# A change to a kernel

A Trainium2 kernel in raw Bass. Each change is traced through the code before it is run; then its result is given, and at the end why.

## The inputs

From the reference program:

~~~python
D_MODEL = 1024
BATCH = 1
SEQ = 256
DEPTH = 2
DEC_BATCH = 1
DEC_SEQ = 32
PAST_LEN = 256
CHUNK = 64
Q_BLOCK = 128
N_A_LAYERS = DEPTH // 2
N_B_LAYERS = DEPTH - N_A_LAYERS
MLA_HEADS = 12
QK_NOPE_DIM = 64
QK_ROPE_DIM = 32
V_HEAD_DIM = 64
Q_LORA = 384
KV_LORA = 256
ROPE_BASE = 10000.0
DIFF_HEADS = 6
DIFF_DIM = 64
MEM_LEN = 256
MEM_HEADS = 4
MEM_DIM = 64
MEM_WIDTH = MEM_HEADS * MEM_DIM
MAIN_WIDTH = MLA_HEADS * V_HEAD_DIM
MIX_WIDTH = MAIN_WIDTH + MEM_WIDTH
A_IN = Q_LORA + KV_LORA + QK_ROPE_DIM + MEM_WIDTH
B_Q = DIFF_HEADS * 2 * DIFF_DIM
B_IN = B_Q + MEM_WIDTH
B_V = DIFF_HEADS * 2 * DIFF_DIM
NUM_BUCKETS = 32
MAX_DISTANCE = 128
N_EXPERTS = 16
N_GROUPS = 4
EXPERTS_PER_GROUP = N_EXPERTS // N_GROUPS
TOP_K = 2
D_EXPERT = 512
DN_ALPHA = (2 * DEPTH) ** 0.25
DN_BETA = (8 * DEPTH) ** -0.25
EPS = 1e-6
kernel_name = 'yoco_mla_diffattn_grouped_moe_stream_step'
~~~

The reference program's inputs, by name, type and shape:

~~~text
x_prompt: float32 [1, 256, 1024]
x_sample: float32 [1, 32, 1024]
cache_mla_ckv: float32 [1, 1, 256, 256]
cache_mla_kpe: float32 [1, 1, 256, 32]
cache_diff_k: float32 [1, 256, 6, 2, 64]
cache_diff_v: float32 [1, 256, 6, 128]
cache_mem_k: float32 [2, 1, 256, 4, 64]
cache_mem_v: float32 [2, 1, 256, 4, 64]
mem_prompt: float32 [1, 256, 1024]
w_in_a: float32 [1, 1024, 928]
q_norm_g: float32 [1, 384]
kv_norm_g: float32 [1, 256]
w_uq: float32 [1, 384, 1152]
w_ukv: float32 [1, 256, 1536]
w_in_b: float32 [1, 1024, 1024]
w_kv_shared: float32 [1024, 1536]
lambda_q1: float32 [1, 64]
lambda_k1: float32 [1, 64]
lambda_q2: float32 [1, 64]
lambda_k2: float32 [1, 64]
diff_norm_g: float32 [1, 128]
rel_bias: float32 [32, 6]
w_mem_kv: float32 [2, 1024, 512]
w_out: float32 [2, 1024, 1024]
ln1_g: float32 [2, 1024]
ln1_b: float32 [2, 1024]
ln2_g: float32 [2, 1024]
ln2_b: float32 [2, 1024]
router_w: float32 [1024, 16]
router_bias: float32 [16]
expert_w_gate: float32 [2, 16, 1024, 512]
expert_w_up: float32 [2, 16, 1024, 512]
expert_w_down: float32 [2, 16, 512, 1024]
~~~

## The kernel

This version passes the check below. Parts that the changes do not touch are left out, as marked.

~~~python
import math
from contextlib import ExitStack
import numpy as np
import concourse.bass as bass
from concourse import mybir
F32 = mybir.dt.float32
I32 = mybir.dt.int32
BF16 = mybir.dt.bfloat16
U32 = mybir.dt.uint32
ALU = mybir.AluOpType
ACT = mybir.ActivationFunctionType
AX = mybir.AxisListType
D = 1024
SEQ, DEC, PAST, MEM = 256, 32, 256, 256
NT = SEQ + DEC
NK = SEQ + PAST + DEC
DEPTH = 2
CHUNK = 64
P = 128
KC = D // P
# ... lines 21 to 24 left out
BQ = BH * 2 * BD
# ... lines 26 to 29 left out
NE, NG, EPG, FE = 16, 4, 4, 512
# ... lines 31 to 35 left out
ALPHA = (2 * DEPTH) ** 0.25
# ... lines 37 to 39 left out
TOKS = [(0, P), (P, P), (2 * P, DEC)]
# ... lines 41 to 86 left out
def encoder_step(nc, ins, outs):
    ctx = ExitStack()
    with ctx:
        def sem(name):
            return ctx.enter_context(nc.semaphore(name))
        ARENA = 52900
        arena = ctx.enter_context(nc.sbuf_tensor("arena", [P, ARENA], F32))
# ... lines 94 to 96 left out
            def cut(self, *dims):
                n = int(np.prod(dims))
                v = arena[:, self.at:self.at + n]
                self.at += n
                assert self.at <= self.end, (self.at, self.end)
                if len(dims) == 2:
                    v = v.rearrange("p (a b) -> p a b", a=dims[0])
                elif len(dims) == 3:
                    v = v.rearrange("p (a b c) -> p a b c", a=dims[0], b=dims[1])
                return v
        SLOT = 4096
        base = Region(0)
        ring = [base.cut(SLOT) for _ in range(6)]
        x_tok = base.cut(3, D)
        x_feat = base.cut(KC, NT)
        const = base.cut(CONST_W)
        router_w = base.cut(KC, NE)
        router_b = base.cut(NE)
        g_q = base.cut(QL // P)
        g_kv = base.cut(KVL)
        g_diff = base.cut(2 * BD)
        eps_col = base.cut(1)
        lam_rows = base.cut(4, BD)
        lam_s = base.cut(8)
        map_coef = base.cut(1)
# ... lines 122 to 127 stand in the diff
        gates = base.cut(2, 3)
        flag = ctx.enter_context(nc.sbuf_tensor("flag", [1, 1], I32))
        starts = ctx.enter_context(nc.sbuf_tensor("starts", [1, PASSES * NE], I32))
        out_row = ctx.enter_context(nc.sbuf_tensor("out_row", [P, 2 * 3], U32))
# ... lines 132 to 134 left out
        ident, ones, tri = cst("ident"), cst("ones"), cst("tri")
        Z = base.at
# ... lines 137 to 139 left out
        ln_par = Region(Z + 3 * D).cut(2, D)
# ... lines 141 to 194 left out
        r_exp = zr.cut(48)
# ... lines 196 to 210 left out
        counts = zr.cut(64)
# ... lines 212 to 227 left out
        presets = sem("presets"); r_cleared = sem("r_cleared")
        w_in = {n: sem("w_" + n) for n in ("mem0", "mem1", "ina", "uq", "ukv", "out0", "kvs", "inb", "out1")}
        gu_in = [sem(f"gu_in{j}") for j in range(2)]
        dn_in = [sem(f"dn_in{j}") for j in range(2)]
        proj_ready = sem("proj_ready")
        evac = {"a": sem("evac_act"), "v": sem("evac_dve")}
        act_own = sem("act_own"); dve_own = sem("dve_own"); pool_own = sem("pool_own")
        kv_done = sem("kv_done")
        kpe_ready = sem("kpe_ready"); kpe_spread = sem("kpe_spread")
        cq_ready = sem("cq_ready"); kv_root = sem("kv_root")
        q_ready = sem("q_ready")
        scores_ready = sem("scores_ready"); stats_ready = sem("stats_ready"); exp_done = sem("exp_done")
        probs_ready = sem("probs_ready"); pt_ready = sem("pt_ready"); pt_copied = sem("pt_copied")
# ... lines 241 to 247 stand in the diff
        packed = [sem(f"packed{j}") for j in range(2)]
        xg_ready = [sem(f"xg_ready{j}") for j in range(2)]
        gu_ready = [sem(f"gu_ready{j}") for j in range(2)]
        sig_ready = [sem(f"sig_ready{j}") for j in range(2)]
# ... lines 252 to 254 left out
        y_ready = [sem(f"y_ready{j}") for j in range(2)]
# ... lines 256 to 258 left out
        back_in = [sem(f"back_in{t}") for t in range(3)]
        OV = ("ov_w", "ov_pk", "ov_xg", "ov_gu", "ov_sig", "ov_h", "ov_ht", "ov_htc", "ov_y", "ov_yc", "ov_st", "ov_dve")
        ov = [{n: sem(f"{n}_{l}") for n in OV} for l in range(DEPTH)]
        out_mem = sem("out_mem"); out_kv = sem("out_kv"); out_dk = sem("out_dk"); out_y = sem("out_y")
        RING0, RING = 5, 3
        stages = [
            ("bias", "v"), ("memx", "av" * 2), ("memkv", "av" * 2), ("x0", "vavav"), ("memt0", "av"),
# ... lines 266 to 275 stand in the diff
            job0[name] = len(order)
            order += who
        def emptied(n):
            return evac[order[n]], order[:n + 1].count(order[n])
        def ring_bank(n):
            return bank[RING0 + n % RING]
        def mine(name, who):
            a = job0[name]
            s = dict(stages)[name]
            return [(k, a + k) for k in range(len(s)) if s[k] == who]
        def job_end(name):
            return job0[name] + len(dict(stages)[name])
# ... lines 288 to 297 left out
        T_LAG, O_LAG = 2, 3
        w_mem = [ring[l][:, :].rearrange("p (k f) -> p k f", k=KC) for l in range(2)]
        w_ina = [ring[2 + i][:, 0:4 * A_IN].rearrange("p (k f) -> p k f", k=4) for i in range(2)]
# ... lines 301 to 308 stand in the diff
        def wait_if(eng, s, value):
            if not isinstance(value, int) or value > 0:
                eng.wait_ge(s, value)
        class Own:
            def __init__(self, eng, own):
                self.eng, self.own, self.n, self.last = eng, own, {}, None
            def __call__(self, ins, s=None):
                s = self.own if s is None else s
                self.n[s.name] = self.n.get(s.name, 0) + 1
                ins.then_inc(s, 1)
                self.last = (s, self.n[s.name])
            def settle(self):
                self.eng.wait_ge(*self.last)
        @block.sync
        def _(sp):
            sp.dma_start(x_tok[:, 0:2, :], ins["x_prompt"][0].rearrange("(t p) d -> p t d", p=P)).then_inc(x_in, 16)
            sp.wait_ge(x_cleared, 1)
            sp.dma_start(x_tok[0:DEC, 2, :], ins["x_sample"][0]).then_inc(x_in, 16)
            for l in range(2):
                sp.dma_start(w_mem[l], ins["w_mem_kv"][l].rearrange("(p k) f -> p k f", k=KC)).then_inc(w_in[f"mem{l}"], 16)
            ina = ins["w_in_a"][0].rearrange("(p k) f -> p k f", k=KC)
            for i in range(2):
                sp.dma_start(w_ina[i], ina[:, 4 * i:4 * i + 4, :]).then_inc(w_in["ina"], 16)
            sp.dma_start(w_ukv, ins["w_ukv"][0].rearrange("(k p) f -> p k f", p=P)).then_inc(w_in["ukv"], 16)
            sp.dma_start(w_uq, ins["w_uq"][0].rearrange("(k p) f -> p k f", p=P)).then_inc(w_in["uq"], 16)
            for n in range(job0["memkv"] + 2, job0["memkv"] + 4):
                sp.wait_ge(*emptied(n))
# ... lines 336 to 340 left out
            for o, c, w in (("ckv", 0, KVL), ("kpe", KVL, ROPE)):
                sp.dma_start(outs[f"new_mla_{o}_prompt"][0, 0].rearrange("(t p) f -> p t f", p=P),
                             ckv_new[:, 0:2, c:c + w]).then_inc(out_kv, 16)
                sp.dma_start(outs[f"new_mla_{o}_sample"][0, 0], ckv_new[0:DEC, 2, c:c + w]).then_inc(out_kv, 16)
            def half_loads(name, src, after):
                sp.wait_ge(proj_ready, job_end(after))
                v = src.rearrange("(p k) f -> p k f", k=KC)
                for i in range(2):
                    sp.dma_start(w_out[i], v[:, 4 * i:4 * i + 4, :]).then_inc(w_in[name], 16)
            def load_up(l, e, j, s):
                for u, name in enumerate(("expert_w_gate", "expert_w_up")):
                    src = ins[name][l][bass.ds(e, 1)].rearrange("o (p k) f -> (o p) k f", k=KC)
                    sp.dma_start(gu[j][:, u], src).then_inc(s, 16)
            def load_down(l, e, j, s):
                src = ins["expert_w_down"][l].rearrange("e (h p c) n -> e p h c n", h=2, c=2)
                for h in range(2):
                    sp.dma_start(dn[j][:, h], src[bass.ds(e, 1), :, h].rearrange("o p c n -> (o p) c n")).then_inc(s, 16)
            def experts(l, before_up0, before_down, before_up1):
                sp.wait_ge(proj_ready, job_end(before_up0))
                load_up(l, 0, 0, gu_in[0])
                sp.wait_ge(proj_ready, job_end(before_down))
                load_down(l, 0, 0, dn_in[0])
                load_down(l, 1, 1, dn_in[1])
                sp.wait_ge(proj_ready, job_end(before_up1))
                load_up(l, 1, 1, gu_in[1])
                with sp.Fori(1, NE // 2) as i:
                    for j in range(2):
                        sp.wait_ge(gu_ready[j], i + 8 * l)
# ... lines 369 to 374 stand in the diff
                with sp.If(more > 0):
                    load_up(l, 0, 0, ov[l]["ov_w"])
                    load_down(l, 0, 0, ov[l]["ov_w"])
                    with sp.Fori(1, NE) as e:
                        sp.wait_ge(ov[l]["ov_y"], (PASSES - 1) * e)
# ... lines 380 to 395 stand in the diff
            sp.wait_ge(out_mem, 64)
            for dst, src in ((mem_raw1[:, 0], outs["new_mem_k_prompt"][1, 0]), (mem_v1, outs["new_mem_v_prompt"][1, 0]),
                             (mem_raw1[:, 1], ins["cache_mem_k"][1, 0]), (smem_v1, ins["cache_mem_v"][1, 0])):
                sp.dma_start(dst, src.rearrange("(t p) h d -> p t (h d)", p=P)).then_inc(mem1_in, 16)
# ... lines 400 to 403 left out
                v = flat[heads, a:a + P * (BIAS_W - 1)].rearrange("h (q w) -> q h w", w=BIAS_W - 1)
                return v[0:rows, :, 0:cols]
            sp.dma_start(bias_p[:, :, 0:P], skewed(0, slice(0, BH), P, P)).then_inc(bias_p_in, 16)
# ... lines 407 to 424 stand in the diff
        def _(pe):
            mm, tr = nc.tensor.matmul, nc.tensor.transpose
            job = [0]
            def fill(name=None):
                n = job[0]
                if name:
                    assert job0[name] == n, (name, n, job0[name])
                if n >= RING:
                    pe.wait_ge(*emptied(n - RING))
# ... lines 434 to 448 stand in the diff
                    kind, h = steps[l][n]
                    if n >= 3:
                        pe.wait_ge(exp_done, s0 + n - 2)
# ... lines 452 to 454 left out
                    if kind == "mp":
                        r = slice(64 * (h % 2), 64 * (h % 2) + 64)
                        for qt in range(2):
                            last = mm(b[:, 256 * qt:256 * qt + 256], q[r, h // 2, P * qt:P * qt + P],
# ... lines 459 to 540 left out
                for n in range(NS[l] + O_LAG):
# ... lines 542 to 544 left out
                    if l == 1 and n == 5:
                        for k in range(RING):
                            pe.wait_ge(*emptied(job[0] - 1 - k))
# ... lines 548 to 553 left out
            def keys_queries(g):
                if g == 0:
                    pe.wait_ge(cq_ready, 1)
                for hh in range(4):
                    h = 4 * g + hh
                    for n in range(2):
# ... lines 560 to 563 left out
                        last.then_inc(proj_ready, 1)
                for hh in range(4):
# ... lines 566 to 570 left out
                    last.then_inc(proj_ready, 1)
                    pe.wait_ge(*emptied(job[0] - 1))
                    b = fill()
                    mm(b[NOPE:QKD, 0:NT], cst("rot", slice(NOPE, QKD)), q_feat[NOPE:QKD, hh, :], start=True, stop=True,
                       tile_position=(64, 64)).then_inc(proj_ready, 1)
            def project_out(l):
                pe.wait_ge(w_in[f"out{l}"], 32)
                for t, (a, n) in enumerate(TOKS[:2]):
                    for c in range(2):
                        b = fill(f"out{l}" if (t, c) == (0, 0) else None)
                        if (t, c) == (0, 0):
                            pe.wait_ge(*emptied(job0[f"out{l}"] - 1))
                            pe.wait_ge(*emptied(job0[f"out{l}"] - 2))
                        for k in range(KC):
# ... lines 585 to 591 stand in the diff
                                  w_out[k // 4][:, k % 4, D // 4 * c:D // 4 * (c + 1)],
# ... lines 593 to 606 stand in the diff
                    for u in range(t):
                        mm(b[0:n, NE * t:NE * (t + 1)], ones[:, 0:n], sel_any[:, NE * u:NE * (u + 1)],
                           start=u == 0, stop=False)
                    mm(b[0:n, NE * t:NE * (t + 1)], tri[0:n, 0:n], sel_any[0:n, NE * t:NE * (t + 1)],
                       start=t == 0, stop=True)
                for t, (a, n) in enumerate(TOKS):
                    last = mm(b[:, 3 * NE:4 * NE], ones[0:n, :], sel_any[0:n, NE * t:NE * (t + 1)],
                              start=t == 0, stop=t == 2)
                last.then_inc(proj_ready, 1)
# ... lines 616 to 641 left out
            def experts(l):
# ... lines 643 to 645 left out
                def up(i, j):
                    pe.wait_ge(gu_in[j], 32 * i + 256 * l + 32)
                    pe.wait_ge(xg_ready[j], i + 8 * l + 1)
                    expert_up(j).then_inc(gu_ready[j], 1)
                def down(i, j):
# ... lines 651 to 656 left out
                    expert_down(j).then_inc(y_ready[j], 1)
# ... lines 658 to 694 left out
            mm(b[0:BH, 0:BIAS_W], rel_tab[0:32, :], onehot[0:32, :], start=True, stop=True).then_inc(proj_ready, 1)
            pe.wait_ge(mem_in_s, 16)
            for t in range(2):
                for k0 in (0, 4):
# ... lines 699 to 701 left out
                    last.then_inc(proj_ready, 1)
            for l in range(2):
                pe.wait_ge(w_in[f"mem{l}"], 16)
                for t in range(2):
                    b = fill("memkv" if (l, t) == (0, 0) else None)
                    if (l, t) == (0, 0):
                        pe.wait_ge(*emptied(job0["memkv"] - 1))
                        pe.wait_ge(*emptied(job0["memkv"] - 2))
# ... lines 710 to 712 left out
                    last.then_inc(proj_ready, 1)
            pe.wait_ge(x_in, 32)
            to_features("x0", x_tok, None, 0)
            pe.wait_ge(*emptied(job0["memkv"] + 1))
            pe.wait_ge(*emptied(job0["memkv"]))
            pe.wait_ge(smem_in, 32)
            for s, src in enumerate((mem_k0[:, 0], smem_k0)):
# ... lines 720 to 723 left out
                last.then_inc(proj_ready, 1)
            pe.wait_ge(w_in["ina"], 32)
            pe.wait_ge(*emptied(job0["x0"] + 4))
            pe.wait_ge(*emptied(job0["x0"] + 3))
            for t, (a, n) in enumerate(TOKS):
# ... lines 729 to 732 left out
                last.then_inc(proj_ready, 1)
            for name, c0, cn in (("cq", 0, 3), ("qm", QL + KVL + ROPE, 2)):
                for c in range(cn):
# ... lines 736 to 739 left out
                    last.then_inc(proj_ready, 1)
            b = fill("cqss")
            pe.wait_ge(*emptied(job0["cq"] + 2))
            for c in range(3):
                last = mm(b[:, 0:NT], ones, cq_sq[:, c, :], start=c == 0, stop=c == 2)
            last.then_inc(proj_ready, 1)
# ... lines 746 to 748 left out
            for c in range(2):
# ... lines 750 to 752 left out
                last.then_inc(proj_ready, 1)
# ... lines 754 to 756 left out
            last.then_inc(proj_ready, 1)
# ... lines 758 to 761 left out
            last.then_inc(proj_ready, 1)
            b = fill()
            mm(b[NOPE:QKD, 0:DEC], ckv_new[0:DEC, 2, KVL:KVL + ROPE], ident[0:DEC, 0:DEC], start=True, stop=True,
               tile_position=(0, 64)).then_inc(proj_ready, 1)
            pe.wait_ge(w_in["ukv"], 16)
            pe.wait_ge(*emptied(job0["ckvt"] + 2))
            pe.wait_ge(*emptied(job0["ckvt"] + 1))
            for i, (a, n) in enumerate(KEYS):
                for c in range(2):
                    b = fill("v0" if (i, c) == (0, 0) else None)
                    for k in range(2):
                        wv = w_ukv[:, k, :].rearrange("p (h f) -> p h f", f=P)[:, 6 * c:6 * c + 6, NOPE:P]
                        last = mm(b[0:n, 0:384].rearrange("p (h f) -> p h f", f=VD), ckv_feat[:, k, a:a + n], wv,
                                  start=k == 0, stop=k == 1)
                    last.then_inc(proj_ready, 1)
            pe.wait_ge(w_in["uq"], 16)
# ... lines 778 to 784 stand in the diff
            pe.wait_ge(w_in["kvs"], 48)
            for t, (a, n) in enumerate(TOKS[:2]):
                for c in range(3):
                    b = fill("kvs" if (t, c) == (0, 0) else None)
                    if (t, c) == (0, 0):
                        pe.wait_ge(*emptied(job0["kvs"] - 1))
                        pe.wait_ge(*emptied(job0["kvs"] - 2))
                    for k in range(KC):
                        last = mm(b[0:n, :], x_feat[:, k, a:a + n], w_kvs[c][:, k, :], start=k == 0, stop=k == KC - 1)
                    last.then_inc(proj_ready, 1)
            b = fill()
# ... lines 796 to 801 left out
            last.then_inc(proj_ready, 1)
            pe.wait_ge(w_in["inb"], 32)
            for c in range(8):
# ... lines 805 to 808 left out
                last.then_inc(proj_ready, 1)
            pe.wait_ge(diff_in, 32)
            for h in range(BH):
                b = fill("kt1" if h == 0 else None)
                if h == 0:
                    for n in (job0["kvs"] + 4, job0["kvs"] + 6):
                        pe.wait_ge(*emptied(n))
                for i, (src, t) in enumerate(((k_new, 0), (k_new, 1), (k_past, 0), (k_past, 1))):
                    last = tr(b[:, P * i:P * i + P], src[:, t, P * h:P * h + P], ident)
                last.then_inc(proj_ready, 1)
            b = fill()
            for h in range(BH):
                last = tr(b[:, DEC * h:DEC * h + DEC], k_new[0:DEC, 2, P * h:P * h + P], ident[0:DEC, 0:DEC])
            last.then_inc(proj_ready, 1)
            pe.wait_ge(mem1_in, 64)
            for s in range(2):
                b = fill("memt1" if s == 0 else None)
                for c in range(2):
                    for t in range(2):
                        last = tr(b[:, MEM * c + P * t:MEM * c + P * t + P], mem_raw1[:, s, t, P * c:P * c + P], ident)
                last.then_inc(proj_ready, 1)
            for n in range(job0["memt1"] - 2, job0["memt1"] + 2):
                pe.wait_ge(*emptied(n))
# ... lines 832 to 838 stand in the diff
        def _(ac):
            own = Own(ac, act_own)
            f = nc.scalar.activation
            def jobs(name):
                for k, n in mine(name, "a"):
                    ac.wait_ge(proj_ready, n + 1)
                    yield k, ring_bank(n)
            def out_of(ins):
                own(ins, evac["a"])
            ac.dma_start(const, ins["constants"]).then_inc(const_in, 16)
            ac.dma_start(rel_tab[0:32, :], ins["rel_bias"]).then_inc(bias_in, 16)
            ac.dma_start(onehot[0:32, :], ins["bucket_onehot"]).then_inc(bias_in, 16)
            ac.dma_start(mem_in, ins["mem_prompt"][0].rearrange("(t p) d -> p t d", p=P)).then_inc(mem_in_s, 16)
            ac.dma_start(smem_k0, ins["cache_mem_k"][0, 0].rearrange("(t p) h d -> p t (h d)", p=P)).then_inc(smem_in, 16)
            ac.dma_start(smem_v, ins["cache_mem_v"][0, 0].rearrange("(t p) h d -> p t (h d)", p=P)).then_inc(smem_in, 16)
            ac.dma_start(router_w, ins["router_w"].rearrange("(p k) e -> p k e", k=KC)).then_inc(small_in, 16)
            ac.dma_start(router_b, ins["router_bias"].partition_broadcast(P)).then_inc(small_in, 16)
            with nc.allow_non_contiguous_dma(reason="384 gains onto partitions"):
                ac.dma_start(g_q, ins["q_norm_g"][0].rearrange("(c p) -> p c", p=P)).then_inc(small_in, 16)
            ac.dma_start(g_kv, ins["kv_norm_g"][0].partition_broadcast(P)).then_inc(small_in, 16)
            ac.dma_start(g_diff, ins["diff_norm_g"][0].partition_broadcast(P)).then_inc(small_in, 16)
            for i, name in enumerate(("lambda_q1", "lambda_k1", "lambda_q2", "lambda_k2")):
                ac.dma_start(lam_rows[:, i, :], ins[name][0].partition_broadcast(P)).then_inc(lam_in, 16)
            def copies(name, dst):
                for k, b in jobs(name):
                    d, s = dst(k, b)
                    out_of(nc.scalar.copy(d, s))
            def feat_dst(k, b):
                if k == 4:
                    return (x_feat[:, :, SEQ:NT], b[:, 0:KC * DEC].rearrange("p (k n) -> p k n", n=DEC))
                t, k0 = k // 2, 4 * (k % 2)
                return x_feat[:, k0:k0 + 4, P * t:P * t + P], b[:, :].rearrange("p (k n) -> p k n", n=P)
# ... lines 871 to 896 left out
            def attention(l):
                s0 = sum(NS[:l])
                def exps(n):
# ... lines 900 to 911 left out
                    elif kind == "dp":
                        for m in range(2):
                            for i, (a, z) in enumerate(SEGS[kind]):
                                c = 2 * i + m
                                last = f(prob1[:, n % 2, m, a:z], prob1[:, n % 2, m, a:z], ACT.Exp,
                                         bias=neg_max[:, n % 3, c:c + 1], accum_out=row_sum[:, n % 3, c:c + 1])
                                if (m, i) != (1, 1):
                                    own(last)
                    else:
                        nk = MEM if kind == "ms" else NSK
                        src = p[:, 0:nk] if kind == "ds" else b[:, 0:nk]
# ... lines 923 to 942 left out
            def keys_queries(g):
                for k, b in jobs(f"kq{g}"):
                    hh = k // 2 % 4
                    if k < 8:
# ... lines 947 to 955 stand in the diff
                return nc.scalar.copy(xg[:, j].rearrange("p k n -> p (k n)"), bank[5 + j][:, :])
            def experts(l):
                def take(i, j):
                    ac.wait_ge(packed[j], i + 8 * l + 1)
                    fill_xg(j).then_inc(xg_ready[j], 1)
                def gate(i, j):
                    ac.wait_ge(gu_ready[j], i + 8 * l + 1)
                    act_expert(j).then_inc(sig_ready[j], 1)
                def store(i, j):
                    at = i + 8 * l
                    wait_if(ac, y_stored[j], 32 * i + 256 * l)
                    ac.wait_ge(y_ready[j], at + 1)
# ... lines 968 to 990 left out
                with ac.If(more > 0):
# ... lines 992 to 994 left out
                    with ac.Fori(0, NE) as e:
                        with ac.Fori(0, PASSES - 1) as q:
# ... lines 997 to 1004 left out
                            for c in range(2):
                                ac.dma_start(y_dram[bass.ds(CAP * e + ROWS * q + ROWS, CAP), 512 * c:512 * c + 512],
                                             y_out[64 * c:64 * c + 64, 0, :]).then_inc(o["ov_st"], 16)
# ... lines 1008 to 1015 stand in the diff
                    out_of(f(r_exp[0:DEC, 2 * NE:3 * NE], b[0:DEC, 2 * NE:3 * NE], ACT.Exp, scale=-1.0))
                for t in range(3):
                    own(nc.scalar.copy(x_part[:, 0, t, :], x_tok[:, t, :]), part_ready)
                for t in range(3):
# ... lines 1020 to 1026 stand in the diff
            def kvs_dst(k, b):
                t, c = k // 3, k % 3
                n = TOKS[t][1]
                kt = (0, 1, 4)[t]
# ... lines 1031 to 1033 left out
            for k, b in jobs("kvs"):
# ... lines 1035 to 1050 left out
        def _(ve):
            own = Own(ve, dve_own)
            V = nc.vector
            tt, ts, stt, red = V.tensor_tensor, V.tensor_scalar, V.scalar_tensor_tensor, V.tensor_reduce
            def step(ins, s=None):
                own(ins, s)
                own.settle()
            def jobs(name):
                for k, n in mine(name, "v"):
                    ve.wait_ge(proj_ready, n + 1)
                    yield k, ring_bank(n)
            def out_of(ins):
                own(ins, evac["v"])
            def copies(name, dst):
                for k, b in jobs(name):
                    d, s = dst(k, b)
                    out_of(V.tensor_copy(d, s))
            def feat_dst(k, b):
                if k == 4:
                    return (x_feat[:, :, SEQ:NT], b[:, 0:KC * DEC].rearrange("p (k n) -> p k n", n=DEC))
                t, k0 = k // 2, 4 * (k % 2)
                return x_feat[:, k0:k0 + 4, P * t:P * t + P], b[:, :].rearrange("p (k n) -> p k n", n=P)
# ... lines 1073 to 1079 left out
            ve.wait_ge(evac["a"], order[:job0["memkv"] + 3].count("a"))
# ... lines 1081 to 1084 left out
            ve.wait_ge(lam_in, 64)
# ... lines 1086 to 1090 left out
            ve.wait_ge(small_in, 80)
            ve.wait_ge(kv_root, 1)
# ... lines 1093 to 1104 left out
            ve.wait_ge(*emptied(job0["cqss"]))
# ... lines 1106 to 1138 left out
            def attention(l):
                s0 = sum(NS[:l])
                def stats(n):
                    kind, h = steps[l][n]
                    ve.wait_ge(scores_ready, s0 + n + 1)
# ... lines 1144 to 1151 left out
                    elif kind == "dp":
                        if s0 + n >= 2:
                            ve.wait_ge(pt_ready, s0 + n - 1)
# ... lines 1155 to 1159 left out
                    elif kind == "ds":
                        if s0 + n >= 2:
                            ve.wait_ge(pt_ready, s0 + n - 1)
# ... lines 1163 to 1168 left out
                def post(n):
                    kind, h = steps[l][n]
                    own.settle()
                    ve.wait_ge(exp_done, s0 + n + 1)
# ... lines 1173 to 1193 left out
                def outputs(n):
                    kind, h = steps[l][n]
                    ve.wait_ge(o_ready, s0 + n + 1)
# ... lines 1197 to 1204 left out
                    else:
                        c = MAIN if kind == "ms" else 256 * h
                        own(V.tensor_copy(mix[0:DEC, 2, c:c + 256], b[0:DEC, 0:256]), o_copied)
                if l == 0:
                    ve.wait_ge(out_mem, 64)
                for n in range(NS[l] + O_LAG):
                    if l == 0 and n < NS[0] and n >= 5 and (n - 5) % 5 == 0:
                        if n == 5:
                            ve.wait_ge(kpe_spread, 1)
                        keys_queries((n - 5) // 5)
                    if n < NS[l]:
                        stats(n)
                    if 1 <= n <= NS[l]:
# ... lines 1218 to 1237 stand in the diff
                step(ts(score, r_exp, 1.0, None, ALU.add))
                step(V.reciprocal(score, score))
                step(tt(biased.rearrange("p (t e) -> p t e", e=NE), score.rearrange("p (t e) -> p t e", e=NE),
                        router_b.unsqueeze(1).broadcast_to([P, 3, NE]), ALU.add))
                def ranks(src, n, g, e, out):
                    v = src.rearrange("p (g e) -> p g e", e=4)
                    other, self_ = (v.unsqueeze(2).broadcast_to([P, n, 4, 4]), v.unsqueeze(3).broadcast_to([P, n, 4, 4]))
                    g4, e4 = (z.rearrange("p (g i j) -> p g i j", i=4, j=4) for z in (g, e))
                    own(tt(g4, other, self_, ALU.is_gt))
                    step(tt(e4, other, self_, ALU.is_equal))
# ... lines 1248 to 1298 left out
            def hidden(j, s, n, signal):
                ts(act[:, j, :], act[:, j, :], 1.0, None, ALU.add).then_inc(s, 1)
                ve.wait_ge(s, n + 1)
                V.reciprocal(act[:, j, :], act[:, j, :]).then_inc(s, 1)
                ve.wait_ge(s, n + 2)
                tt(act[:, j, :], act[:, j, :], bank[j][:, 0:256], ALU.mult).then_inc(s, 1)
                ve.wait_ge(s, n + 3)
                tt(hid[:, j, :], act[:, j, :], bank[j][:, 256:512], ALU.mult).then_inc(signal, 1)
            def hidden_t(j, signal):
                V.tensor_copy(hid_t[:, j].rearrange("p c n -> p (c n)"), bank[2][:, 0:256]).then_inc(signal, 1)
            def experts(l):
                def form(i, j):
                    ve.wait_ge(sig_ready[j], i + 8 * l + 1)
                    hidden(j, dve_moe, 6 * i + 3 * j + 48 * l, h_ready[j])
                def turned(i, j):
                    ve.wait_ge(ht_ready[j], i + 8 * l + 1)
                    hidden_t(j, ht_copied[j])
                def pair(i, last=False):
                    turned(i, 0)
                    form(i, 1)
                    turned(i, 1)
                    if not last:
                        form(i + 1, 0)
                form(0, 0)
                pair(0)
                with ve.Fori(1, NE // 2 - 1) as i:
                    pair(i)
                pair(NE // 2 - 1, last=True)
                ve.wait_ge(starts_ready, l + 1)
                more = ve.value_load(flag[0:1, 0:1], min_val=0, max_val=1)
                with ve.If(more > 0):
                    o = ov[l]
                    with ve.Fori(0, NE) as e:
                        with ve.Fori(0, PASSES - 1) as q:
                            n = (PASSES - 1) * e + q
                            ve.wait_ge(o["ov_sig"], n + 1)
                            hidden(0, o["ov_dve"], 3 * (PASSES - 1) * e + 3 * q, o["ov_h"])
                            ve.wait_ge(o["ov_ht"], n + 1)
# ... lines 1337 to 1366 stand in the diff
            after_attention(0)
            copies("x2", feat_dst)
            for k, b in jobs("kvs"):
                if k == 6:
                    for c in range(3):
                        for j in range(4):
                            at = 4 * P * c + P * j
                            dst = k_new[0:DEC, 2, at:at + P] if at < BQ else v_all[0:DEC, 4, at - BQ:at - BQ + P]
                            own(V.tensor_copy(dst, b[DEC * j:DEC * (j + 1), P * c:P * (c + 1)]),
                                evac["v"] if (c, j) == (2, 3) else None)
                    continue
# ... lines 1378 to 1395 left out
            ve.wait_ge(bias_p_in, 96)
            for c in (CHUNK, 384 - CHUNK):
                step(V.memset(bias_p[0:CHUNK, :, c:c + CHUNK], MASKED))
            ve.wait_ge(out_dk, 64)
# ... lines 1400 to 1406 left out
            ve.wait_ge(ss_root, 1)
# ... lines 1408 to 1415 left out
        def _(po):
# ... lines 1417 to 1421 left out
            for c, w, name in ((0, KVL, "ckv"), (KVL, ROPE, "kpe")):
                po.dma_start(ckv_past[:, :, c:c + w],
                             ins["cache_mla_" + name][0, 0].rearrange("(t p) f -> p t f", p=P)).then_inc(cache_in, 16)
            po.wait_ge(*emptied(job0["bias"]))
            po.dma_start(bias_dram, bias_row[0:BH, :].unsqueeze(1).broadcast_to([BH, BIAS_ROWS, BIAS_W])).then_inc(bias_out, 16)
            po.wait_ge(*emptied(job0["kpet"] + 1))
# ... lines 1428 to 1432 left out
            def ln_load(g, b, l):
                for i, name in enumerate((g, b)):
                    po.dma_start(ln_par[:, i, :], ins[name][l].partition_broadcast(P)).then_inc(ln_in, 16)
            def layer(l):
# ... lines 1437 to 1440 left out
                po.wait_ge(ln_done, 6 * l + 3)
# ... lines 1442 to 1469 left out
_OUTS = [("y_prompt", (1, SEQ, D)), ("y_sample", (1, DEC, D)),
# ... lines 1471 to 1475 left out
def kernel(**inputs):
# ... lines 1477 to 1481 left out
    arrays.update(constants=constants, bucket_onehot=onehot)
    arrays = {f"in_{name}": a for name, a in arrays.items()}
    ins = {name[3:]: nc.dram_tensor(name, a.shape, mybir.dt.from_np(a.dtype), kind="ExternalInput").ap()
           for name, a in arrays.items()}
    outs = {name: nc.dram_tensor(f"out_{name}", shape, F32, kind="ExternalOutput").ap() for name, shape in _OUTS}
# ... lines 1487 to 1489 left out
~~~

## The check

Each version is built for the chip and then run in the instruction-level simulator with its race detector on. The run must end, and the outputs must be finite and agree with the reference within bounds. A version can fail by a data race, a semaphore race, a deadlock, NaN or inf, wrong values, a read of memory that it has not written, or a refusal by the build. The simulator fills memory that was never written with NaN and refuses most reads of bytes that still belong to an earlier tile.

## Change 1, to the kernel above

~~~diff
--- before.py
+++ after.py
@@ -122,6 +122,7 @@
         bn = base.cut(3, 12)
         mean_var = base.cut(3, 2)
         rstd = base.cut(3, 1)
+        shift = base.cut(3, 1)
         neg_max = base.cut(3, 4)
         row_sum = base.cut(3, 4)
         row_inv = base.cut(3, 4)
@@ -241,7 +242,8 @@
         o_ready = sem("o_ready"); o_copied = sem("o_copied")
         lam_sum = sem("lam_sum"); lam_exp = sem("lam_exp")
         ss_ready = sem("ss_ready"); ss_root = sem("ss_root"); mix_ready = sem("mix_ready")
-        var_ready = sem("var_ready"); var_root = sem("var_root"); ln_done = sem("ln_done")
+        var_ready = sem("var_ready"); var_root = sem("var_root")
+        scale_ready = sem("scale_ready"); normed = sem("normed"); ln_done = sem("ln_done")
         r_expd = sem("r_expd"); sel_ready = sem("sel_ready")
         pick_ready = sem("pick_ready"); starts_ready = sem("starts_ready")
         part_ready = sem("part_ready"); rest_ready = sem("rest_ready")
@@ -266,10 +268,10 @@
             ("ckv", "aaa"), ("cq", "aaa"), ("qm", "av"), ("cqss", "a"), ("ckvt", "vav"), ("kpet", "vv"),
             ("v0", "av" * 5),
             ("kq0", "av" * 4 + "av" * 4), ("kq1", "av" * 4 + "av" * 4), ("kq2", "av" * 4 + "av" * 4),
-            ("mixt0", "avava"), ("out0", "v" * 5), ("x1", "avava"), ("logit0", "a"), ("rank0", "v"),
+            ("mixt0", "avava"), ("out0", "vvvv"), ("xa0", "av"), ("outs0", "v"), ("xb0", "av"), ("xc0", "a"), ("logit0", "a"), ("rank0", "v"),
             ("x2", "avava"),
             ("kvs", "av" * 3 + "v"), ("qd", "av" * 4), ("kt1", "vavavav"), ("memt1", "av"),
-            ("mixt1", "avava"), ("out1", "v" * 5), ("x3", "avava"), ("logit1", "a"), ("rank1", "v"),
+            ("mixt1", "avava"), ("out1", "vvvv"), ("xa1", "av"), ("outs1", "v"), ("xb1", "av"), ("xc1", "a"), ("logit1", "a"), ("rank1", "v"),
         ]
         job0, order = {}, ""
         for name, who in stages:
@@ -301,8 +303,8 @@
         w_uq = ring[4][:, 0:3 * AH * QKD].rearrange("p (k f) -> p k f", k=3)
         w_ukv = ring[5][:, 0:2 * AH * 128].rearrange("p (k f) -> p k f", k=2)
         w_out = [ring[2 + i][:, :].rearrange("p (k f) -> p k f", k=4) for i in range(2)]
-        w_kvs = [ring[i][:, :].rearrange("p (k f) -> p k f", k=KC) for i in (0, 1, 4)]
-        w_inb = w_out
+        w_kvs = [ring[i][:, :].rearrange("p (k f) -> p k f", k=KC) for i in (2, 3, 5)]
+        w_inb = [ring[i][:, :].rearrange("p (k f) -> p k f", k=4) for i in (0, 1)]
         gu = [arena[:, 2 * j * SLOT:2 * (j + 1) * SLOT].rearrange("p (u k f) -> p u k f", u=2, k=KC) for j in range(2)]
         dn = [ring[4 + j][:, :].rearrange("p (h c n) -> p h c n", h=2, c=2) for j in range(2)]
         block = ctx.enter_context(nc.Block())
@@ -369,6 +371,9 @@
                         load_up(l, 2 * i + j, j, gu_in[j])
                         sp.wait_ge(y_ready[j], i + 8 * l)
                         load_down(l, 2 * i + j, j, dn_in[j])
+                if l == 0:
+                    sp.wait_ge(gu_ready[1], 8)
+                    load_kvs(0)
                 sp.wait_ge(starts_ready, l + 1)
                 more = sp.value_load(flag[0:1, 0:1], min_val=0, max_val=1)
                 sp.wait_ge(y_ready[0], 8 * (l + 1))
@@ -380,16 +385,19 @@
                         load_up(l, e, 0, ov[l]["ov_w"])
                         load_down(l, e, 0, ov[l]["ov_w"])
                     sp.wait_ge(ov[l]["ov_y"], (PASSES - 1) * NE)
+            def load_kvs(c):
+                kvs = ins["w_kv_shared"].rearrange("(p k) f -> p k f", k=KC)
+                sp.dma_start(w_kvs[c], kvs[:, :, 512 * c:512 * (c + 1)]).then_inc(w_in["kvs"], 16)
             half_loads("out0", ins["w_out"][0], "qm")
-            experts(0, "memkv", "kq2", "out0")
-            kvs = ins["w_kv_shared"].rearrange("(p k) f -> p k f", k=KC)
-            for c in range(3):
-                sp.dma_start(w_kvs[c], kvs[:, :, 512 * c:512 * (c + 1)]).then_inc(w_in["kvs"], 16)
-            sp.wait_ge(gu_ready[1], 8)
+            experts(0, "memkv", "kq2", "outs0")
+            sp.wait_ge(y_ready[1], 8)
+            for t in range(3):
+                sp.wait_ge(back_in[t], 32)
+            for c in (1, 2):
+                load_kvs(c)
             inb = ins["w_in_b"][0].rearrange("(p k) f -> p k f", k=KC)
             for i in range(2):
                 sp.dma_start(w_inb[i], inb[:, 4 * i:4 * i + 4, :]).then_inc(w_in["inb"], 16)
-            sp.wait_ge(y_ready[1], 8)
             sp.wait_ge(ln_done, 6)
             sp.dma_start(k_past, ins["cache_diff_k"][0].rearrange("(t p) h m d -> p t (h m d)", p=P)).then_inc(diff_in, 16)
             sp.dma_start(v_all[:, 2:4, :], ins["cache_diff_v"][0].rearrange("(t p) h d -> p t (h d)", p=P)).then_inc(diff_in, 16)
@@ -407,18 +415,19 @@
             sp.dma_start(bias_p[:, :, P:3 * P], skewed(P, slice(0, BH), P, 2 * P)).then_inc(bias_p_in, 16)
             for j in range(4):
                 sp.dma_start(bias_s[32 * j:32 * j + 32], skewed(SEQ, slice(j // 2, BH, 2), DEC, NSK)).then_inc(bias_p_in, 16)
-            half_loads("out1", ins["w_out"][1], "qd")
-            for n in range(job_end("kvs") - 2, job_end("kvs")):
+            half_loads("out1", ins["w_out"][1], "kvs")
+            for n in (job0["kvs"] + 4, job0["kvs"] + 6):
                 sp.wait_ge(*emptied(n))
             for o, src, f in (("k", k_new, "(t p) h m d -> p t (h m d)"), ("v", v_all, "(t p) h d -> p t (h d)")):
                 sp.dma_start(outs[f"new_diff_{o}_prompt"][0].rearrange(f, p=P), src[:, 0:2, :]).then_inc(out_dk, 16)
                 t = 2 if o == "k" else 4
                 sp.dma_start(outs[f"new_diff_{o}_sample"][0].rearrange(f.replace("(t p)", "p").replace("p t", "p")), src[0:DEC, t, :]).then_inc(out_dk, 16)
-            experts(1, "kvs", "kvs", "out1")
-            sp.wait_ge(ln_done, 12)
-            sp.dma_start(outs["y_prompt"][0].rearrange("(t p) d -> p t d", p=P), x_tok[:, 0:2, :]).then_inc(out_y, 16)
-            sp.dma_start(outs["y_sample"][0], x_tok[0:DEC, 2, :]).then_inc(out_y, 16)
-            sp.wait_ge(out_y, 32)
+            experts(1, "qd", "kvs", "outs1")
+            for t, (a, n) in enumerate(TOKS):
+                sp.wait_ge(ln_done, 9 + t + 1)
+                dst = outs["y_prompt"][0, a:a + n] if t < 2 else outs["y_sample"][0]
+                sp.dma_start(dst, x_tok[0:n, t, :]).then_inc(out_y, 16)
+            sp.wait_ge(out_y, 48)
             sp.wait_ge(out_kv, 64)
             sp.wait_ge(out_dk, 64)
         @block.tensor
@@ -434,15 +443,18 @@
                 job[0] += 1
                 return ring_bank(n)
             def to_features(name, src, ready, before):
-                for t, (a, n) in enumerate(TOKS):
+                for t in range(3):
                     if ready is not None:
                         pe.wait_ge(ready, before + t + 1)
-                    per = 4 if t < 2 else 8
-                    for k0 in range(0, KC, per):
-                        b = fill(name if t == 0 and k0 == 0 else None)
-                        for k in range(per):
-                            last = tr(b[:, k * n:(k + 1) * n], src[0:n, t, k0 + k::KC], ident[0:n, 0:n])
-                        last.then_inc(proj_ready, 1)
+                    tile_to_features(name if t == 0 else None, src, t)
+            def tile_to_features(name, src, t):
+                n = TOKS[t][1]
+                per = 4 if t < 2 else 8
+                for k0 in range(0, KC, per):
+                    b = fill(name if k0 == 0 else None)
+                    for k in range(per):
+                        last = tr(b[:, k * n:(k + 1) * n], src[0:n, t, k0 + k::KC], ident[0:n, 0:n])
+                    last.then_inc(proj_ready, 1)
             def attention(l):
                 s0 = sum(NS[:l])
                 def scores(n):
@@ -585,7 +597,9 @@
                             last = mm(b[0:n, :], x_feat[:, k, a:a + n], w_out[k // 4][:, k % 4, 512 * c:512 * (c + 1)],
                                       start=k == 0, stop=k == KC - 1)
                         last.then_inc(proj_ready, 1)
-                b = fill()
+                pe.wait_ge(ln_done, 6 * l + 1)
+                tile_to_features(f"xa{l}", x_tok, 0)
+                b = fill(f"outs{l}")
                 for k in range(KC):
                     for c in range(4):
                         last = mm(b[DEC * c:DEC * (c + 1), 0:D // 4], x_feat[:, k, SEQ:NT],
@@ -593,14 +607,23 @@
                                   start=k == 0, stop=k == KC - 1, tile_position=(0, DEC * c))
                 last.then_inc(proj_ready, 1)
             def route(l):
+                pe.wait_ge(ln_done, 6 * l + 2)
+                tile_to_features(f"xb{l}", x_tok, 1)
+                def logits(b, tiles):
+                    for t in tiles:
+                        a, n = TOKS[t]
+                        for k in range(KC):
+                            last = mm(b[0:n, NE * t:NE * (t + 1)], x_feat[:, k, a:a + n], router_w[:, k, :],
+                                      start=k == 0, stop=k == KC - 1)
+                    return last
+                for n in range(2):
+                    pe.wait_ge(*emptied(job0[f"xb{l}"] + n))
+                logits(ring_bank(job0[f"logit{l}"]), (0, 1))
+                pe.wait_ge(ln_done, 6 * l + 3)
+                tile_to_features(f"xc{l}", x_tok, 2)
                 b = fill(f"logit{l}")
-                pe.wait_ge(*emptied(job0[f"logit{l}"] - 1))
-                pe.wait_ge(*emptied(job0[f"logit{l}"] - 2))
-                for t, (a, n) in enumerate(TOKS):
-                    for k in range(KC):
-                        last = mm(b[0:n, NE * t:NE * (t + 1)], x_feat[:, k, a:a + n], router_w[:, k, :],
-                                  start=k == 0, stop=k == KC - 1)
-                last.then_inc(proj_ready, 1)
+                pe.wait_ge(*emptied(job0[f"xc{l}"]))
+                logits(b, (2,)).then_inc(proj_ready, 1)
                 b = fill(f"rank{l}")
                 pe.wait_ge(sel_ready, l + 1)
                 for t, (a, n) in enumerate(TOKS):
@@ -778,7 +801,6 @@
             attention(0)
             to_features("mixt0", mix, mix_ready, 0)
             project_out(0)
-            to_features("x1", x_tok, ln_done, 0)
             route(0)
             experts(0)
             to_features("x2", x_tok, ln_done, 3)
@@ -832,7 +854,6 @@
             attention(1)
             to_features("mixt1", mix, mix_ready, 3)
             project_out(1)
-            to_features("x3", x_tok, ln_done, 6)
             route(1)
             experts(1)
         @block.scalar
@@ -947,9 +968,11 @@
                         out_of(nc.scalar.copy(k_feat[0:NOPE, g % 2, hh, 0:NK // 2], b[0:NOPE, 0:NK // 2]))
                     else:
                         out_of(nc.scalar.mul(q_feat[0:QKD, hh, :], b[0:QKD, 0:NT], QKD ** -0.5))
-            def roots(n):
-                ac.wait_ge(var_ready, n + 1)
-                own(f(rstd, mean_var[:, :, 1:2], ACT.Sqrt, bias=eps_col, scale=1.0), var_root)
+            def normalise(n, t):
+                ac.wait_ge(var_ready, 3 * n + t + 1)
+                own(f(rstd[:, t, :], mean_var[:, t, 1:2], ACT.Sqrt, bias=eps_col, scale=1.0), var_root)
+                ac.wait_ge(scale_ready, 3 * n + t + 1)
+                own(f(x_tok[:, t, :], x_tok[:, t, :], ACT.Identity, bias=shift[:, t, :], scale=rstd[:, t, :]), normed)
             def act_expert(j):
                 return f(act[:, j, :], bank[j][:, 0:256], ACT.Exp, scale=-1.0)
             def fill_xg(j):
@@ -1008,8 +1031,12 @@
                             ac.wait_ge(o["ov_st"], 32 * n + 32)
             def after_attention(l):
                 copies(f"mixt{l}", feat_dst)
-                roots(2 * l)
-                copies(f"x{2 * l + 1}", feat_dst)
+                normalise(2 * l, 0)
+                copies(f"xa{l}", feat_dst)
+                normalise(2 * l, 1)
+                normalise(2 * l, 2)
+                copies(f"xb{l}", lambda k, b: feat_dst(k + 2, b))
+                copies(f"xc{l}", lambda k, b: feat_dst(k + 4, b))
                 ac.wait_ge(r_cleared, l + 1)
                 for k, b in jobs(f"logit{l}"):
                     own(f(r_exp[:, 0:2 * NE], b[:, 0:2 * NE], ACT.Exp, scale=-1.0))
@@ -1020,7 +1047,8 @@
                     ac.wait_ge(rest_ready, 6 * l + t + 1)
                     own(nc.scalar.copy(x_part[:, 1, t, :], x_rest[:, t, :]), part_ready)
                 experts(l)
-                roots(2 * l + 1)
+                for t in range(3):
+                    normalise(2 * l + 1, t)
             attention(0)
             after_attention(0)
             copies("x2", feat_dst)
@@ -1218,20 +1246,21 @@
                         post(n - 1)
                     if n >= O_LAG:
                         outputs(n - O_LAG)
-            def layernorm(n, signal):
-                for t in range(3):
-                    for c in range(2):
-                        own(V.bn_stats(bn[:, t, 6 * c:6 * c + 6], x_tok[:, t, 512 * c:512 * c + 512]))
-                    own.settle()
-                    own(V.bn_aggr(mean_var[:, t, :], bn[:, t, :]), var_ready if t == 2 else None)
-                ve.wait_ge(var_root, n + 1)
-                step(V.reciprocal(rstd, rstd))
+            def ln_stats(n, t):
+                for c in range(2):
+                    own(V.bn_stats(bn[:, t, 6 * c:6 * c + 6], x_tok[:, t, 512 * c:512 * c + 512]))
+                own.settle()
+                own(V.bn_aggr(mean_var[:, t, :], bn[:, t, :]), var_ready)
+            def ln_scale(n, t):
+                ve.wait_ge(var_root, 3 * n + t + 1)
+                step(V.reciprocal(rstd[:, t, :], rstd[:, t, :]))
+                step(stt(shift[:, t, :], mean_var[:, t, 0:1], -1.0, rstd[:, t, :], ALU.mult, ALU.mult), scale_ready)
+            def ln_finish(n, t):
                 ve.wait_ge(ln_in, 32 * (n + 1))
-                for t in range(3):
-                    x = x_tok[:, t, :]
-                    step(ts(x, x, mean_var[:, t, 0:1], rstd[:, t, :], ALU.subtract, ALU.mult))
-                    step(tt(x, x, ln_par[:, 0, :], ALU.mult))
-                    step(tt(x, x, ln_par[:, 1, :], ALU.add), signal)
+                ve.wait_ge(normed, 3 * n + t + 1)
+                x = x_tok[:, t, :]
+                step(tt(x, x, ln_par[:, 0, :], ALU.mult))
+                step(tt(x, x, ln_par[:, 1, :], ALU.add), ln_done)
             def route(l):
                 for_rows = lambda v: v.rearrange("p (g e) -> p g e", e=EPG)
                 ve.wait_ge(*emptied(job0[f"logit{l}"]))
@@ -1337,30 +1366,49 @@
                             hidden_t(0, o["ov_htc"])
             def after_attention(l):
                 copies(f"mixt{l}", feat_dst)
+                own(V.memset(counts, 0.0))
+                step(V.memset(r_exp, 0.0), r_cleared)
                 for k, b in jobs(f"out{l}"):
-                    if k < 4:
-                        x = x_tok[:, k // 2, 512 * (k % 2):512 * (k % 2) + 512]
-                        out_of(stt(x, x, ALPHA, b[:, :], ALU.mult, ALU.add))
-                        continue
+                    t = k // 2
+                    x = x_tok[:, t, 512 * (k % 2):512 * (k % 2) + 512]
+                    out_of(stt(x, x, ALPHA, b[:, :], ALU.mult, ALU.add))
+                    if k % 2:
+                        own.settle()
+                        ln_stats(2 * l, t)
+                        ln_scale(2 * l, t)
+                        if t == 0:
+                            ln_finish(2 * l, 0)
+                copies(f"xa{l}", feat_dst)
+                ln_finish(2 * l, 1)
+                for k, b in jobs(f"outs{l}"):
                     for c in range(4):
                         x = x_tok[0:DEC, 2, D // 4 * c:D // 4 * (c + 1)]
                         own(stt(x, x, ALPHA, b[DEC * c:DEC * (c + 1), 0:D // 4], ALU.mult, ALU.add),
                             evac["v"] if c == 3 else None)
-                own(V.memset(counts, 0.0))
-                step(V.memset(r_exp, 0.0), r_cleared)
-                layernorm(2 * l, ln_done)
-                copies(f"x{2 * l + 1}", feat_dst)
+                own.settle()
+                ln_stats(2 * l, 2)
+                ln_scale(2 * l, 2)
+                copies(f"xb{l}", lambda k, b: feat_dst(k + 2, b))
+                ln_finish(2 * l, 2)
                 route(l)
                 experts(l)
                 for t in range(3):
                     own(ts(x_tok[:, t, :], x_tok[:, t, :], ALPHA, None, ALU.mult))
                 own.settle()
-                for t, (a, n) in enumerate(TOKS):
+                def combine(t):
+                    n = TOKS[t][1]
                     ve.wait_ge(back_in[t], 32 * (l + 1))
                     for s in range(2):
                         step(stt(x_tok[0:n, t, :], back[0:n, s, t, :], gates[0:n, s, t:t + 1], x_tok[0:n, t, :],
                                  ALU.mult, ALU.add))
-                layernorm(2 * l + 1, ln_done)
+                    ln_stats(2 * l + 1, t)
+                    ln_scale(2 * l + 1, t)
+                combine(0)
+                combine(1)
+                ln_finish(2 * l + 1, 0)
+                combine(2)
+                ln_finish(2 * l + 1, 1)
+                ln_finish(2 * l + 1, 2)
             attention(0)
             for t in range(3):
                 step(V.memset(bn[:, t, 0:1], 0.0), mix_ready)
~~~

### Trace

1. The diff, hunk by hunk.
- `shift = base.cut(3, 1)`: 3 floats per partition, so Z moves by 12 bytes.
- New semaphores `scale_ready` and `normed`.
- Stages: `out` drops to 4 jobs. `xa` (2), `outs` (1), `xb` (2) and `xc` (1) replace the fifth out job and x1/x3.
- `w_kvs` moves to ring 2, 3, 5; `w_inb` to ring 0, 1.
- SP: `load_kvs(0)` inside `experts(0)`, new `back_in` waits, new `half_loads`/`experts` thresholds, three y stores.
- PE: `tile_to_features`, a split `project_out`, logits split around xc.
- ACT: `normalise` per tile writes `x_tok`. DVE: `ln_stats`, `ln_scale`, `ln_finish`, `combine`; the memsets of `counts` and `r_exp` move ahead of the out jobs.

2. Job numbering. With o = job0["out0"]: out is o..o+3, xa o+4 and o+5, outs o+6, xb o+7 and o+8, xc o+9, logit o+10, rank o+11. PE fills out four times, then xa twice, outs, xb twice, xc, logit, rank. The `fill` name assertion holds at each named stage, and the job total equals the old 5+5+1+1.

3. Does PE write the logit bank too early? `logits(ring_bank(job0[...]), (0, 1))` runs before `fill`. Job o+10 shares its bank with o+7, which is xb+0. The loop waits `emptied(xb+0)` and `emptied(xb+1)` first. xc at o+9 takes the bank of o+6 and `fill` waits for it. Those two waits close the question. Tile 2's `start=True` clears written bits over the bank but not data, as the Trainium skill's PSUM page states; tiles 0 and 1 have already finished accumulating, so their values stay.

4. Are the features complete when logits read them? evac counts are cumulative: xb+0 is an "a" job and covers xa's "a"; xb+1 is "v" and covers xa's "v". Tile 2 waits `emptied(job0[xc])`. The `x_feat` overwrites also hold: xa writes columns 0:128 after proj_ready passes o+4, so out jobs o and o+1 are complete; xb writes 128:256 after all out jobs; xc writes SEQ:NT after outs has read them. `feat_dst(k+2)` gives t=1 with k0=0 and 4; `feat_dst(k+4)` gives the decode tile.

5. Deadlock, first layer.
- DVE empties o and o+1, settles, raises var_ready to 1 and waits var_root 1.
- ACT, past mixt, does the root, then waits scale_ready 1; DVE gives it; ACT raises normed to 1; DVE finishes and ln_done is 1.
- PE starts xa: job o+4 needs only emptied(o+1). ACT copies it. DVE takes o+2 and o+3, raises var_ready to 2 and waits var_root 2; ACT reaches `normalise(0,1)` after that copy.
- PE's o+5 needs emptied(o+2), already given. DVE copies it, and ln_done becomes 2.
- outs at o+6 needs emptied(o+3), done. DVE raises var_ready to 3; ACT is already in `normalise(0,2)`. xb follows ln_done 2, with emptied(o+4) and (o+5) met.
- DVE copies xb and calls `ln_finish(0,2)`; normed 3 precedes ACT's xb copy, so nothing circles back. PE then does xc. This chain completes.

6. Second norm, n=1: DVE combines tile 0 (var_ready 4), scales (scale_ready 4), combines tile 1 (5), finishes 0, combines 2 (6), finishes 1 and 2. ACT takes 4, 5, 6 in order. Layer 1 gives 7..12. ln_done stays six per layer in tile order, so `6*l+3` on Pool and `3+t+1` for x2 keep their meaning.

7. Hazards on the small columns. bn_stats pair, settle, bn_aggr, var_ready; ACT reads mean_var and writes rstd; DVE waits var_root; reciprocal and shift are both `step`. ACT reads rstd and shift after scale_ready. Their next writes follow DVE's `ve.wait_ge(normed, ...)` for that tile. The shift operands are all [P,1] fp32 in SBUF, a legal scalar_tensor_tensor; -mean·rstd is the correct bias for `scale*x + bias`, which is the ACTIVATE formula in the Trainium skill's ScalarE page.

8. ACT now writes `x_tok`. DVE's tile writes settle before bn_stats, and var_ready follows. DVE's gain and offset wait for normed. PE transposes wait ln_done. The x_part copies come after proj_ready of logit, which PE raised after ln_done 3. The outs path writes four slices of the decode tile and settles on the last; VectorE's queue is strict FIFO per the Trainium skill, and bn_stats comes after that wait. Rows 32..127 of tile 2 were cleared at the start and stay finite.

9. Weight buffers. gu[1] is ring 2-3, dn[1] is ring 5, gu[0] is ring 0-1, and overflow uses gu[0] and dn[0] only.
- `load_kvs(0)` into ring 2 waits gu_ready[1] ≥ 8, the last up on slot 1. kvs 1 into ring 3 is under the same wait; kvs 2 into ring 5 waits y_ready[1] ≥ 8.
- inb into ring 0-1 waits y_ready[0] ≥ 8, and `ov_y` if the branch runs.
- w_in["kvs"] reaches 48 and inb 32, as PE expects.
- out1 into ring 2-3 waits proj_ready past kvs, so kvs reads are over. `experts(1, "qd", ...)` reloads ring 0-1 after the inb reads; downs into 4-5 follow kvs; `load_up(…,1,1)` into ring 2-3 follows outs.

10. Does the `back_in` wait hang or alias? Each tile's 32 is what DVE also waits for in layer 0. Layer 1 increments need layer 1 experts, which need SP to move on. Pool's lines for it are left out, but no printed line makes the gathers depend on a later SP load. `load_kvs` is defined before `experts(0)` is called.

11. Stores of k_new and v_all: job0["kvs"]+4 is "a" and +6 is "v", so both evacuators are covered. The y stores wait ln_done 10, 11, 12; out_y totals 48.

12. Early memset of `counts` and `r_exp`: it now follows only mixt job 3, while PE may still transpose mix tile 2 for job 4. Would they overlap mix? Their region `zr` is separate by name from mix and its base is left out. Attention's PE work precedes mixt on an in-order queue; an overlay on mix tile 2 would race. ACT waits r_cleared before writing r_exp. The printed lines show no overlap.

13. Space: the arena is unchanged at 52900 floats and growth is 3 floats; the tail of the regions cannot be formed. Two semaphores more is small.

14. Weighing: no printed line yields a failure. The riskiest new access is the early logits write into the bank of o+7, closed by `pe.wait_ge(*emptied(job0[f"xb{l}"] + n))`. Residual doubt sits in the moved memsets and the left-out regions. The forecast is a pass.

Verdict before the run: it passes the check (chance of passing: 83 in 100).

### Result

The version passed the check.

## Why change 1 passed

A near version failed with a data race:

~~~text
RaceCondition: Single-core race (core 0)
READ(arena) without proper synchronization with prior op WRITE(arena) which is Activation instruction #239, but this READ is only synchronized with Activation instructions through #238. The current op is SDMA packets on HWDGE queue of SP (qSPDynamicHW) engines 0,1,2,3,4,5,6,7,8,9,10,11,12,13,14,15 (#101 on engine 0).
Prior Instruction I-4315 : ACT TensorCopy wait:S[proj_ready]>=115 out=[dt.float32@arena_set+33879:[[52900, 128], [1, 256]]] in=[dt.float32@bank5_set:[[512, 128], [1, 256]]]  update:S[act_own]++1
[cut]
~~~

From that version to this one:

~~~diff
--- before.py
+++ after.py
@@ -417,5 +417,5 @@
                 sp.dma_start(bias_s[32 * j:32 * j + 32], skewed(SEQ, slice(j // 2, BH, 2), DEC, NSK)).then_inc(bias_p_in, 16)
             half_loads("out1", ins["w_out"][1], "kvs")
-            for n in range(job_end("kvs") - 2, job_end("kvs")):
+            for n in (job0["kvs"] + 4, job0["kvs"] + 6):
                 sp.wait_ge(*emptied(n))
             for o, src, f in (("k", k_new, "(t p) h m d -> p t (h m d)"), ("v", v_all, "(t p) h d -> p t (h d)")):
~~~

The tightest place is the store of `k_new` and `v_all`. The "kvs" stage is `"av" * 3 + "v"`: ACT empties jobs 0, 2, 4 and DVE empties 1, 3, 5, 6. The near version waited on `range(job_end("kvs") - 2, job_end("kvs"))`, which is jobs 5 and 6, both DVE. This version waits on `(job0["kvs"] + 4, job0["kvs"] + 6)`, the last job of each engine.

The message fits. Summing the stages gives job0["kvs"] = 110, so job 4 is number 114. ACT waits for `proj_ready` 115, and 114 % 3 = 0 selects bank5, as printed for I-4315.

In the passing kernel before the change, the same range was protected by `half_loads("out1", ..., "qd")`. PE's last qd `fill` needs `emptied` of qd job 4, an ACT job after kvs job 4. The change shortened that wait to "kvs". The last kvs fill then proves only that job 3 is empty, so the explicit wait must name job 4.

The rule comes from the code and the message: a DMA must be ordered behind every engine's writes to its source, directly or through what another engine had itself waited for, because one engine's count says nothing of another's work that it had not waited for.

The trace in hindsight. The forecast was right. Step 11 decided it: `job0["kvs"]+4` is an ACT job and +6 a DVE job, so both evacuators are covered. It did not mention that the older "qd" wait had been hiding the gap, and step 14 ranked the early logits write as the riskiest instead. Step 10 rested on Pool lines left out, step 12 on a region base left out, and step 8 on the clearing of tile 2's rows, which is also left out. The pass settles those doubts for the simulator only; nothing here was run on a chip.

To carry over. When a change moves a queue's wait to an earlier stage, list what the old wait proved indirectly, and check that the remaining waits cover, directly or indirectly, the last job of each engine that writes the data being stored.
